# A change to a kernel

A Trainium2 kernel in raw Bass. Each change is traced through the code before it is run; then its result is given, and at the end why.

## The inputs

From the reference program:

~~~python
D_MODEL = 1024
BATCH = 1
SEQ = 512
DEPTH = 1
A_HEADS = 8
A_HEAD_DIM = 64
A_WIDTH = A_HEADS * A_HEAD_DIM
DILATED_PATTERNS = ((128, 1), (512, 4), (2048, 16))
BAND_BLOCK = 128
REL_BUCKETS = 32
REL_MAX_DIST = 2048
M_HEADS = 8
M_NOPE = 64
M_ROPE = 32
M_V = 64
M_Q_LORA = 768
M_KV_LORA = 256
M_WIDTH = M_HEADS * M_V
ROPE_THETA = 10000.0
Q_BLOCK = 128
D_FF = -(-8 * D_MODEL // (3 * 256)) * 256
N_MOD = 6
EPS = 1e-6
NEG_INF = -1e30
IN_SIZES = (3 * A_WIDTH, M_Q_LORA, M_KV_LORA, M_ROPE, D_MODEL, D_MODEL)
IN_WIDTH = 3 * A_WIDTH + M_Q_LORA + M_KV_LORA + M_ROPE + 2 * D_MODEL
IN_SPLIT_POINTS = (3 * A_WIDTH,
                   3 * A_WIDTH + M_Q_LORA,
                   3 * A_WIDTH + M_Q_LORA + M_KV_LORA,
                   3 * A_WIDTH + M_Q_LORA + M_KV_LORA + M_ROPE,
                   3 * A_WIDTH + M_Q_LORA + M_KV_LORA + M_ROPE + D_MODEL)
DEPTH_2 = 2
GRID_W = 64
CTX_LEN = 256
MIX_WIDTH = D_MODEL
FOURIER_WIDTH = MIX_WIDTH // 4
F_OFF = 0
def setup_inputs(seed=0):
    out = dict(first_inputs(seed))
    for name, value in second_inputs(seed + 1).items():
        if name != "x":
            out[name + "_2"] = value
    return out
def setup_inputs(seed=0):
    import zlib
    import numpy as np
    out = dict(_drawn_inputs(seed))
    spreads = {}
    factors = {'rel_bias': 3.728,
     'b_ada': 2.903,
     'g_mix': 8.0,
     'g_q_lora': 8.0,
     'g_kv_lora': 8.0,
     'g_ffn': 3.269,
     'ctx_2': 4.459,
     'norm1_g_2': 8.0,
     'norm2_g_2': 6.864,
     'q_norm_g_2': 8.0,
     'k_norm_g_2': 8.0}
    for name, (base, spread) in spreads.items():
        noise = np.random.default_rng([zlib.crc32(name.encode()), seed]).standard_normal(out[name].shape)
        drawn = base * np.exp(spread * noise) if base else spread * noise
        out[name] = __import__('jax').numpy.asarray(drawn.astype(out[name].dtype))
    for name, factor in factors.items():
        out[name] = (out[name] * factor).astype(out[name].dtype)
    return out
~~~

## The kernel

This version passes the check below. Parts that the changes do not touch are left out, as marked.

~~~python
from contextlib import ExitStack
import numpy as np
import concourse.bass as bass
from concourse import mybir
NCONST = 11
P = 128
D = 1024
DC = D // P
T, TC = 512, 4
C, CC = 256, 2
A = T + C
AC = TC + CC
EPS = 1e-6
NEG = -1e30
HA, HD = 8, 64
HM, NOPE, ROPE, MV = 8, 64, 32, 64
# ... lines 17 to 22 left out
LAYERS = 2
HQ, HKV, HB = 4, 2, 128
NE = 16
CAPX, CAPC = 2 * T // NE, 2 * C // NE
# ... lines 27 to 33 left out
AX = mybir.AxisListType.X
# ... lines 35 to 56 left out
        self.slots, self.at, self.pos = slots, {}, 0
        self.used = [0] * slots
        self.body = None
    def add(self, stage, n=1):
        for i in range(n):
            s = self.pos % self.slots
            self.at[(stage, i)] = [s, self.used[s], 0]
            if self.body is not None:
                self.body.append((stage, i))
            self.used[s] += 1
            self.pos += 1
# ... lines 68 to 71 left out
        self.body, self.before = [], list(self.used)
# ... lines 73 to 81 left out
SET = {"x": dict(n=CAPX, parts=P // CAPX, w=D * CAPX // P, tok=T, tc=TC, t0=0, at=0),
       "c": dict(n=CAPC, parts=P // CAPC, w=D * CAPC // P, tok=C, tc=CC, t0=TC, at=T)}
def plan():
    b, r = Ring(BANKS), Ring(SLOTS)
    def side(stage, t):
        for s in SIDE_AT.get((stage, t), ()):
            n, j = SIDE[s]
            if j == 0 and n > 0:
# ... lines 90 to 101 stand in the diff
    for t in range(2):
        r.add(("va", t)); b.add(("va", t), TC); side("va", t)
    def attn(tag, heads, qi, segs, kc):
        b.add((tag, "S", 0), qi * segs)
        for h in range(heads):
            if h + 1 < heads:
                b.add((tag, "S", h + 1), qi * segs)
            b.add((tag, "T", h), kc)
            b.add((tag, "O", h))
# ... lines 111 to 139 left out
    for i in range(LAYERS):
        sets = SETS[i]
# ... lines 142 to 154 left out
        for s in sets:
            nk = A if s == "x" else C
            attn((i, s), HQ, SET[s]["tc"], 2 if s == "x" else 1, nk // P)
        for t in range(4):
            r.add((i, "out", t)); b.add((i, "out", t), 2 * len(sets))
# ... lines 160 to 166 stand in the diff
            b.at[((i, "ht"), k)] = b.next_step()
        b.add((i, "posT"))
        def gather(e):
# ... lines 170 to 201 left out
def constants():
# ... lines 203 to 211 left out
    count = (delta >= 0) * ((delta <= 128) * 1 + (delta % 4 == 0) * 1 + (delta % 16 == 0) * 1)
# ... lines 213 to 231 left out
    row, col = (n // 64).astype(np.float32), (n % 64).astype(np.float32)
# ... lines 233 to 250 left out
        for m, at in ((T, 0), (C, T)):
# ... lines 252 to 257 left out
def build(nc, I, out):
    bank_plan, ring_plan = plan()
    with ExitStack() as ctx:
# ... lines 261 to 267 left out
        HT = sb("HT", [P, DC, A])
        WN = 22016
        W = sb("W", [P, WN])
        acc = sb("acc", [P, 2, D])
        inv = sb("inv", [P, 512])
        ident, ones = sb("ident", [P, P]), sb("ones", [P, 512])
# ... lines 274 to 278 left out
        wr = sb("wr", [P, LAYERS, DC, NE])
# ... lines 280 to 286 left out
        stat = sb("stat", [P, 6, 2, TC])
        freq = sb("freq", [P, 2])
        relT = sb("relT", [P, HA])
        rev_dram = nc.dram_tensor("rev_bias", (HA, RL), F32).ap()
        full = [sem(f"bank_full{i}") for i in range(BANKS)]
        free = [sem(f"bank_free{i}") for i in range(BANKS)]
        loaded = [sem(f"tile_loaded{i}") for i in range(SLOTS)]
        used = [sem(f"tile_used{i}") for i in range(SLOTS)]
# ... lines 295 to 301 stand in the diff
        class Counts:
            def __init__(self, own=None):
                self.own, self.n = own, 0
                self.seen, self.it, self.per, self.given = {}, None, {}, {}
            def grown(self, value, per):
                return value if self.it is None else self.it * per + value
            def next(self, name, k=1):
                self.seen[name] = self.seen.get(name, 0) + k
                return S[name], self.grown(self.seen[name], self.per.get(name, 0))
            def stepped(self):
                self.n += 1
                return S[self.own]
            def steps(self):
                return S[self.own], self.grown(self.n, self.per.get(self.own, 0))
# ... lines 316 to 332 left out
            def bank(self, stage, i=0):
                return ps[bank_plan.at[(stage, i)][0]]
            def fills(self, stage, i=0):
                return full[bank_plan.at[(stage, i)][0]]
            def freed(self, stage, i=0):
                return free[bank_plan.at[(stage, i)][0]]
            def full(self, stage, i=0):
                s, u, per = bank_plan.at[(stage, i)]
                return full[s], self.grown(u + 1, per)
            def read(self, stage, i=0, before=False, after=0):
                s, u, per = bank_plan.at[(stage, i)]
                v = u + 1 - (per if before else 0) + (per * (after - 1) if after else 0)
                assert v > 0
                return free[s], self.grown(v, per)
            def free(self, stage, i=0, after=()):
                s, u, per = bank_plan.at[(stage, i)]
                want = {s: (u, per)}
                for stage2, i2, before in after:
                    s2, u2, per2 = bank_plan.at[(stage2, i2)]
                    u2 += 1 - (per2 if before else 0)
                    want[s2] = (max(u2, want.get(s2, (0, 0))[0]), per2)
                return [(free[s2], self.grown(u2, per2)) for s2, (u2, per2) in want.items() if u2 > 0]
# ... lines 355 to 364 left out
            def spent(self, stage, i=0):
                s, u, per = ring_plan.at[(stage, i)]
                return used[s], self.grown(u + 1, per)
# ... lines 368 to 371 left out
        QKA, VA = wv(4096, 8, T), wv(8192, TC, 512)
        QM, KM, VM = wv(4096, HM, T), wv(8192, HM, T), wv(12288, TC, 512)
        CQ, CKV = wv(14336, 6, T), wv(17408, 2, T)
        P1 = wv(14336, 8, 512)
        PT1 = wv(18432, 4, 512)
        MB = wv(20480, 2, 512)
        MASK = MB[:, 0:1, :]
# ... lines 379 to 384 left out
        ctok = W[:, 4096:4096 + 2 * D].rearrange("p (t d) -> p t d", d=D)
# ... lines 386 to 388 left out
        RTMP = wv(19456, 2, T)
# ... lines 390 to 392 left out
        QKB = wv(3072, 6, A)
# ... lines 394 to 401 left out
        P2 = wv(9216, 2 * TC, A)
        PT2 = wv(15360, AC, 512)
        HTOK = wv(0, AC, D)
        LG = wv(6144, AC, NE)
# ... lines 406 to 409 left out
        AT = W[0:NE, 6656:6656 + A]
        MK = W[0:NE, 7424:7424 + A]
        RK = W[0:NE, 8192:8192 + A]
        at = 9472
# ... lines 414 to 429 left out
        def _(sp):
            me = Counts()
            def put(stage, i, src, dst):
                for tile_used, count in me.vacant(stage, i):
                    sp.wait_ge(tile_used, count)
                sp.dma_start(dst(me.slot(stage, i)), src).then_inc(me.landed(stage, i)[0], 16)
# ... lines 436 to 438 left out
            def rows(w, k0, c0=0, n=D):
                return w[k0 * P:(k0 + 2) * P, c0:c0 + n].rearrange("(k p) n -> p k n", p=P), \
                    (lambda t: t[:, 0:2 * n].rearrange("p (k n) -> p k n", k=2))
            def side(stage, t):
                for s in SIDE_AT.get((stage, t), ()):
                    n, j = SIDE[s]
                    blk, v, _ = VECTORS[n]
# ... lines 446 to 451 stand in the diff
            w_in = I["w_in"][0]
            for t in range(4):
# ... lines 454 to 500 left out
            for t in range(TC):
                sp.wait_ge(*me.next("fin_ready", 1))
                sp.dma_start(out[0, t * P:(t + 1) * P, :], HTOK[:, t, :]).then_inc(S["out_stored"], 16)
            sp.wait_ge(S["out_stored"], 16 * TC)
        @block.gpsimd
        def _(pool):
            me = Counts()
            k = 0
            pool.wait_ge(S["rows_loaded"], 16 * (len(ROWS) + 1))
            for t in range(TC):
                pool.dma_start(xtok[:, t, :], I["x"][0, t * P:(t + 1) * P, :]).then_inc(S["tok_loaded"], 16)
            for t in range(CC):
                pool.dma_start(ctok[:, t, :], I["ctx_2"][0, t * P:(t + 1) * P, :]).then_inc(S["tok_loaded"], 16)
            for dst, src in ((perm[:, :], I["perm1"]), (iota[:, :], I["iota"]), (flip[:, :], I["flip"]), (ONEHOT, I["onehot"]),
                             (LNC, I["lncount"]), (freq[NOPE:QK, :], I["ropecol"]),
                             (dft64[:, :], I["dft64"]),
                             (wp[:, 0], I["w_pool_2"][0].rearrange("(g h) c d -> (h c) g d", h=2)),
                             (wp[:, 1], I["w_pool_2"][1].rearrange("(g h) c d -> (h c) g d", h=2)),
                             (wr[:, 0], I["w_router_2"][0].rearrange("(k p) n -> p k n", p=P)),
                             (wr[:, 1], I["w_router_2"][1].rearrange("(k p) n -> p k n", p=P))):
                pool.dma_start(dst, src).then_inc(S["consts_loaded"], 16)
                k += 1
            assert k == NCONST
            pool.wait_ge(*me.next("rev_ready"))
            pool.dma_start(rev_dram, REV).then_inc(S["rev_stored"], 16)
            pool.wait_ge(S["rev_stored"], 16)
            for h in range(HA):
                if h >= 2:
                    pool.wait_ge(S["smax_ready"], TC * (h - 1))
                src = bass.AP(rev_dram.tensor, h * RL, [[1, P], [1, 512]])
                pool.dma_start(MB[:, h % 2, :], src).then_inc(S[f"bias_loaded{h % 2}"], 16)
            pool.wait_ge(S["smax_ready"], TC * HA)
            pool.dma_start(MASK[:, 0, :], I["causal"]).then_inc(S["mask_loaded"], 16)
            pool.wait_ge(S["merged"], 1)
            pool.dma_start(rope[:, :, :].rearrange("p a b -> p (a b)"), I["axial"]).then_inc(S["axial_loaded"], 16)
# ... lines 536 to 543 left out
        def _(act):
# ... lines 545 to 547 left out
            for name, n in ROWS:
                src = I[name]
                dst = prow[r % P:r % P + n, r // P, :]
                act.dma_start(dst, src).then_inc(S["rows_loaded"], 16)
                r += n
            act.dma_start(POSI[NOPE:QK, :], I["positions"].to_broadcast([ROPE, T])).then_inc(S["pos_loaded"], 16)
            act.dma_start(relT[0:BUCKETS, :], I["rel_bias"].rearrange("h b -> b h"),
                          allow_slow_non_contiguous=True).then_inc(S["pos_loaded"], 16)
            def norm(*streams):
# ... lines 557 to 560 left out
                for n, cnt, src, sq, iv, b, dst, stands in streams:
                    act.wait_ge(*me.next("ms_ready"))
                    act.activation(iv, iv, ACT.Sqrt).then_inc(S["inv_ready"], 1)
                for n, cnt, src, sq, iv, b, dst, stands in streams:
                    if b is not None:
# ... lines 566 to 589 stand in the diff
                        exps(h + 1)
                    for kc in range(kc_n):
                        q0 = P * kc if causal else 0
                        act.wait_ge(*me.full((tag, "T", h), kc))
                        b = me.bank((tag, "T", h), kc)
                        act.activation(ptbuf[:, kc, q0:P * qi_n], b[:, q0:P * qi_n], ACT.Copy).then_inc(
                            me.freed((tag, "T", h), kc), 1)
            act.wait_ge(*me.next("pcol_ready"))
# ... lines 598 to 600 left out
            for c in range(DC):
                act.wait_ge(*me.full("xin", 2 * c))
                b = me.bank("xin", 2 * c)
                act.activation(XC[:, c, 0:T], b[:, :], ACT.Copy).then_inc(me.freed("xin", 2 * c), 1)
                act.wait_ge(*me.full("xin", 2 * c + 1))
                b = me.bank("xin", 2 * c + 1)
                act.activation(XC[:, c, T:A], b[:, 0:C], ACT.Copy).then_inc(me.freed("xin", 2 * c + 1), 1)
# ... lines 608 to 611 left out
            act.wait_ge(*me.next("ang_ready"))
            act.activation(rope[NOPE:QK, 1, :], ANG[NOPE:QK, 2, :], ACT.Sin).then_inc(S["sincos_ready"], 1)
            act.wait_ge(*me.next("ang_ready"))
# ... lines 615 to 620 left out
            for t in range(4):
                for j in range(2):
                    act.wait_ge(*me.full(("uq", t), j))
                    b = me.bank(("uq", t), j)
# ... lines 625 to 631 stand in the diff
                        act.wait_ge(*me.next("merged"))
                    for k in range(2):
                        act.wait_ge(*me.full(("merge", t), 4 * j + 2 * k + 1))
# ... lines 635 to 637 left out
            act.wait_ge(*me.next("merged"))
# ... lines 639 to 648 left out
            for i in range(LAYERS):
# ... lines 650 to 659 left out
                for t in (2, 3, 4):
                    for k in range(in_banks(i, t)):
                        ch, a0, n = next(units)
# ... lines 663 to 683 left out
                for s in sets:
                    n, a0 = SET[s]["tok"], SET[s]["at"]
                    for k in range(SET[s]["tc"]):
                        act.wait_ge(*me.full((i, "f1", s), k))
                        b = me.bank((i, "f1", s), k)
                        act.activation(UB[:, k, :], b[:, :], ACT.Copy).then_inc(me.freed((i, "f1", s), k), 1)
                    for f in range(2):
                        act.wait_ge(*me.full((i, "f2", s), f))
                        b = me.bank((i, "f2", s), f)
                        act.activation(FR[:, f, a0:a0 + n], b[:, 0:n], ACT.Copy).then_inc(me.freed((i, "f2", s), f), 1)
                    for f in range(2):
                        act.wait_ge(*me.full((i, "f3", s), f))
                        b = me.bank((i, "f3", s), f)
                        act.activation(HT[:, f, a0:a0 + n], b[:, 0:n], ACT.Copy).then_inc(me.freed((i, "f3", s), f), 1)
                for s in sets:
                    attn((i, s), HQ, SET[s]["tc"], A if s == "x" else C, (A if s == "x" else C) // P, P2, PT2, False,
                         float(np.float32(HB ** -0.5)))
                out_of = lambda c, k: me.read((i, "out", c // 2), len(sets) * (c % 2) + k)
                streams = [(T, DC, x1, lambda c: SQX[:, c, 0:T], inv[:, :], lambda c: mod2[:, i, 0, 3, c:c + 1], hx,
                            lambda c: out_of(c, 0)),
# ... lines 704 to 709 stand in the diff
                act.activation(lg, lg, ACT.Exp).then_inc(S["ex_ready"], 1)
                for k in range(2 * na):
                    act.wait_ge(*me.full((i, "ht"), k))
                    b = me.bank((i, "ht"), k)
                    act.activation(HTOK[:, k // 2, 512 * (k % 2):512 * (k % 2) + 512], b[:, :], ACT.Copy).then_inc(
                        me.freed((i, "ht"), k), 1)
                def turn(e, par):
                    for s in sets:
# ... lines 718 to 720 left out
                        act.activation(E["XS" + s][:, par * w:(par + 1) * w], b[:, 0:w], ACT.Copy).then_inc(
# ... lines 722 to 747 left out
        def _(dve):
# ... lines 749 to 783 left out
            def ada(stage, j_tile, j, csets):
                dve.wait_ge(*me.landed(stage, j_tile))
                tile = me.slot(stage, j_tile).rearrange("p (k n) -> p k n", k=2)
                for kk in range(2):
                    kc = 2 * j + kk
                    for s, c0 in enumerate(csets):
                        col = cond[:, c0 + kc:c0 + kc + 1]
                        if kc == 0:
                            ins = v.tensor_scalar(acc[:, s, :], tile[:, kk, :], col, None, ALU.mult)
                        else:
                            dve.wait_ge(*me.steps())
                            ins = v.scalar_tensor_tensor(acc[:, s, :], tile[:, kk, :], col, acc[:, s, :],
# ... lines 796 to 858 left out
            for dst, turn_, shift in ((2, 0.0, 0.0), (3, 0.25, float(np.pi / 2))):
# ... lines 860 to 872 left out
                v.scalar_tensor_tensor(ANG[R_, dst, :], ANG[R_, 1, :], -C3, ANG[R_, dst, :],
                                                ALU.mult, ALU.add).then_inc(me.stepped(), 1)
                dve.wait_ge(*me.steps())
                v.tensor_scalar(ANG[R_, dst, :], ANG[R_, dst, :], shift, 3.1415925, ALU.add, ALU.min).then_inc(me.stepped(), 1)
                dve.wait_ge(*me.steps())
                v.tensor_scalar(ANG[R_, dst, :], ANG[R_, dst, :], -3.1415925, None, ALU.max)\
                    .then_inc(S["ang_ready"], 1)
            dve.wait_ge(*me.next("sincos_ready", 2))
            v.tensor_scalar(rope[R_, 1, :], rope[R_, 1, :], freq[R_, 1:2], None, ALU.mult).then_inc(me.stepped(), 1)
            for t in range(4):
                for j in range(2):
                    dve.wait_ge(*me.full(("qk", t), j))
                    b = me.bank(("qk", t), j)
                    ins = v.tensor_scalar(QKA[:, 2 * t + j, :], b[:, :], HD ** -0.5, None, ALU.mult) if t < 2 \
                        else v.tensor_copy(QKA[:, 2 * t + j, :], b[:, :])
                    ins.then_inc(me.freed(("qk", t), j), 1)
                side("qk", t)
            for t in range(2):
                for k in range(TC):
                    dve.wait_ge(*me.full(("va", t), k))
# ... lines 893 to 899 stand in the diff
                        n = P * (qi + 1) if causal else nk
                        part = lambda k: stat[:, k, h % 2, qi:qi + 1]
                        for sg in range(segs):
                            dve.wait_ge(*me.full((tag, "S", h), qi * segs + sg))
                            b = me.bank((tag, "S", h), qi * segs + sg)
                            w = min(n, 512 * sg + 512) - 512 * sg
                            if scale == 1.0:
                                v.reduce_max(part(0), b[:, 0:w], AX, negate=True).then_inc(S["smax_ready"], 1)
                            else:
                                v.reduce_max(part((3, 5)[sg]), b[:, 0:w], AX).then_inc(me.stepped(), 1)
                        if scale != 1.0:
                            dve.wait_ge(*me.steps())
                            other = part(5) if segs == 2 else part(3)
                            v.tensor_scalar(part(0), part(3), other, -scale, ALU.max, ALU.mult).then_inc(
                                S["smax_ready"], 1)
                def divide(h):
                    for qi in range(qi_n):
                        n = P * (qi + 1) if causal else nk
                        row = pbuf[:, TC * (h % 2) + qi, 0:n]
                        for sg in range(segs):
                            dve.wait_ge(*me.read((tag, "S", h), qi * segs + sg))
                        if segs == 2:
                            v.tensor_tensor(stat[:, 1, h % 2, qi:qi + 1], stat[:, 1, h % 2, qi:qi + 1],
                                            stat[:, 4, h % 2, qi:qi + 1], ALU.add).then_inc(me.stepped(), 1)
                            dve.wait_ge(*me.steps())
                        v.reciprocal(stat[:, 2, h % 2, qi:qi + 1], stat[:, 1, h % 2, qi:qi + 1]).then_inc(
                            me.stepped(), 1)
                        dve.wait_ge(*me.steps())
# ... lines 928 to 959 stand in the diff
                        rows(h + 1)
                    dve.wait_ge(*me.full((tag, "O", h)))
# ... lines 962 to 968 stand in the diff
                    dve.wait_ge(*me.full(("cq", t), j))
                    b = me.bank(("cq", t), j)
# ... lines 971 to 986 left out
            def rotate(rng, src, dst, bankname, i, n, sig):
# ... lines 988 to 994 left out
                ins = v.tensor_tensor(dst, RTMP[rng, 0, 0:n], RTMP[rng, 1, 0:n], ALU.add)
# ... lines 996 to 998 left out
                else:
                    ins.then_inc(me.signs(sig), 1)
# ... lines 1001 to 1011 left out
            for h in range(HM):
# ... lines 1013 to 1015 left out
            for k in range(TC):
                dve.wait_ge(*me.full("vm", k))
# ... lines 1018 to 1025 stand in the diff
                    for k in range(2):
                        dve.wait_ge(*me.full(("merge", t), 4 * j + 2 * k))
                        b = me.bank(("merge", t), 4 * j + 2 * k)
                        dve.wait_ge(*me.read(("merge", t), 4 * j + 2 * k + 1))
                        v.tensor_tensor(GS[:, 2 + k, :], b[:, :], GS[:, k, :], ALU.mult).then_inc(
# ... lines 1031 to 1033 left out
                    v.tensor_tensor(MERGED[:, 2 * t + j, :], GS[:, 2, :], GS[:, 3, :], ALU.add)\
                        .then_inc(S["merged"], 1)
                    dve.wait_ge(S["merged"], 2 * t + j + 1)
            def add_back(stage, i, c, gate, s):
# ... lines 1038 to 1041 left out
                v.scalar_tensor_tensor(xs, b[:, 0:o["tok"]], gate[:, c:c + 1], xs, ALU.mult, ALU.add).then_inc(
# ... lines 1043 to 1062 left out
            for i in range(LAYERS):
# ... lines 1064 to 1071 left out
                for t in (2, 3, 4):
                    for k in range(in_banks(i, t)):
                        ch, a0, n = next(units)
# ... lines 1075 to 1096 left out
                for s in sets:
                    o = SET[s]
                    n, a0 = o["tok"], o["at"]
# ... lines 1100 to 1103 left out
                    for g in range(2):
# ... lines 1105 to 1118 left out
                        dve.wait_ge(*me.steps())
                        v.tensor_tensor(d, d, invcount[:, g, a0:a0 + n], ALU.mult).then_inc(me.stepped(), 1)
                        dve.wait_ge(*me.steps())
                        v.tensor_tensor(d, d, PB[:, g, a0:a0 + n], ALU.subtract).then_inc(S["pd_ready"], 1)
                    for g in range(2):
# ... lines 1124 to 1126 left out
                        v.tensor_scalar(HT[:, 2 + g, a0:a0 + n], b[:, 0:n], pcol[:, c0:c0 + 1], None,
                                                   ALU.mult)\
                            .then_inc(me.freed((i, "pw", s), g), 1)
                for s in sets:
                    for g in range(2):
                        dve.wait_ge(*me.read((i, "pw", s), g))
                        dve.wait_ge(*me.read((i, "f3", s), g))
# ... lines 1134 to 1140 stand in the diff
                    for j in range(2):
                        for k, s in enumerate(sets):
                            add_back((i, "out", t), len(sets) * j + k, 2 * t + j, mod2[:, i, k, 2, :], s)
                norm(*[((i, "n2x"), T, DC, D, x1, lambda c: ac2[:, i, 0, 1, c:c + 1], hx, inv[:, :], "scaled"),
                       ((i, "n2c"), C, DC, D, xc, lambda c: ac2[:, i, 1, 1, c:c + 1], hc, ivc, "scaled")][:len(sets)])
                dve.wait_ge(*me.own_signs("scaled"))
                v.memset(PA[:, :, :], -1.0).then_inc(me.stepped(), 1)
                for s in sets:
# ... lines 1149 to 1160 stand in the diff
                v.tensor_tensor(LG[:, 0:na, :], LG[:, 0:na, :], bc(0), ALU.subtract).then_inc(S["lg_ready"], 1)
                dve.wait_ge(*me.next("ex_ready"))
                v.reduce_sum(L1[:, 1, 0:na], LG[:, 0:na, :], AX).then_inc(me.stepped(), 1)
                dve.wait_ge(*me.steps())
                v.reciprocal(L1[:, 2, 0:na], L1[:, 1, 0:na]).then_inc(me.stepped(), 1)
                dve.wait_ge(*me.steps())
                v.tensor_tensor(LG[:, 0:na, :], LG[:, 0:na, :], bc(2), ALU.mult).then_inc(me.stepped(), 1)
                dve.wait_ge(*me.steps())
                v.tensor_copy(PA[:, 0:NE, AC:AC + na], LG[:, 0:na, :].rearrange("p a e -> p e a"))\
                    .then_inc(S["aff_ready"], 1)
                for k, s in enumerate(sets):
                    o = SET[s]
                    a0, n = o["at"], o["tok"]
                    dve.wait_ge(*me.full((i, "aT"), k))
                    b = me.bank((i, "aT"), k)
                    v.tensor_copy(AT[:, a0:a0 + n], b[0:NE, 0:n]).then_inc(me.freed((i, "aT"), k), 1)
                    dve.wait_ge(*me.read((i, "aT"), k))
                    for _ in range(o["n"] // 8):
                        v.max(TOP, AT[:, a0:a0 + n]).then_inc(me.stepped(), 1)
# ... lines 1180 to 1269 left out
        def _(pe):
            me = Counts()
            spent = []
            def mm(o, l, r, start, stop):
                ins = nc.tensor.matmul(o, l, r, start=start, stop=stop)
                if spent and not stop:
                    ins.then_inc(me.used_up(*spent.pop(0)), 1)
                return ins
            def tr(o, src, idt, inner=False):
                ins = nc.tensor.transpose(o, src, idt)
# ... lines 1280 to 1290 left out
            def mod_mm(stage, sets):
                for bank_free, count in me.free(stage):
                    pe.wait_ge(bank_free, count)
                b = me.bank(stage)
                for s in range(sets):
                    for c in range(DC):
                        last = mm(b[:, s * DC + c:s * DC + c + 1], acc[:, s, c * P:(c + 1) * P], ones[:, 0:1],
                                  True, True)
                last.then_inc(me.fills(stage), 1)
# ... lines 1300 to 1305 left out
            def norm(stage, n, cnt, sq):
# ... lines 1307 to 1309 left out
                for c in range(cnt):
                    pe.wait_ge(*me.next("sq_ready"))
                    last = mm(b[:, 0:n], ones[:, 0:P], sq(c), c == 0, c == cnt - 1)
                last.then_inc(me.fills(stage), 1)
# ... lines 1314 to 1316 left out
            def dense(stage, t, c0, m, rhs, k=DC, width=None, o=None, fresh=None):
# ... lines 1318 to 1321 left out
                for kc in range(k):
                    if fresh is not None:
                        pe.wait_ge(*me.next(fresh))
                    r = rhs(kc)
                    oo = b[0:m, 0:width] if o is None else o(b)
# ... lines 1327 to 1334 stand in the diff
                    pe.wait_ge(bank_free, count)
                b = me.bank("xin", 2 * c)
                for t in range(TC):
                    last = nc.tensor.transpose(b[:, t * P:(t + 1) * P], xtok[:, t, c * P:(c + 1) * P], ident[:, :])
                last.then_inc(me.fills("xin", 2 * c), 1)
                for bank_free, count in me.free("xin", 2 * c + 1):
                    pe.wait_ge(bank_free, count)
                b = me.bank("xin", 2 * c + 1)
                for t in range(CC):
                    last = nc.tensor.transpose(b[:, t * P:(t + 1) * P], ctok[:, t, c * P:(c + 1) * P], ident[:, :])
# ... lines 1345 to 1350 stand in the diff
            pe.wait_ge(S["pos_loaded"], 32)
            for k, (c0, n) in enumerate(((0, 512), (512, RL - 512))):
                for bank_free, count in me.free("rel", k):
                    pe.wait_ge(bank_free, count)
                b = me.bank("rel", k)
                mm(b[0:HA, 0:n], relT[0:BUCKETS, :], ONEHOT[:, c0:c0 + n], True, True).then_inc(me.fills("rel", k), 1)
# ... lines 1357 to 1362 left out
            for t in range(2):
                w = tile(("va", t), DC, 256)
                for k in range(TC):
                    for bank_free, count in me.free(("va", t), k):
                        pe.wait_ge(bank_free, count)
                    b = me.bank(("va", t), k)
                    for kc in range(DC):
                        last = mm(b[:, 0:256], HT[:, kc, k * P:(k + 1) * P], w[:, kc, :], kc == 0, kc == DC - 1)
# ... lines 1371 to 1377 stand in the diff
                        pe.wait_ge(S[f"bias_loaded{h % 2}"], 16 * (h // 2 + 1))
                    for qi in range(qi_n):
                        n = P * (qi + 1) if causal else nk
                        for sg in range(segs):
                            k0, k1 = 512 * sg, min(n, 512 * sg + 512)
# ... lines 1383 to 1389 stand in the diff
                scores(0)
                for h in range(heads):
                    if h + 1 < heads:
                        scores(h + 1)
                    pe.wait_ge(*me.next("p_ready", qi_n))
                    for kc in range(kc_n):
                        for bank_free, count in me.free((tag, "T", h), kc):
                            pe.wait_ge(bank_free, count)
                        b = me.bank((tag, "T", h), kc)
                        for qi in range(kc if causal else 0, qi_n):
                            last = nc.tensor.transpose(b[:, P * qi:P * qi + P],
                                                       pbuf[:, TC * (h % 2) + qi, P * kc:P * kc + P], ident[:, :])
                        last.then_inc(me.fills((tag, "T", h), kc), 1)
                    for bank_free, count in me.free((tag, "O", h)):
                        pe.wait_ge(bank_free, count)
                    b = me.bank((tag, "O", h))
                    for kc in range(kc_n):
                        q0 = P * kc if causal else 0
                        pe.wait_ge(*me.read((tag, "T", h), kc))
                        last = mm(o(b, h)[:, q0:P * qi_n], v_(h, kc), ptbuf[:, kc, q0:P * qi_n],
                                  kc == 0, kc == kc_n - 1)
                    last.then_inc(me.fills((tag, "O", h)), 1)
            def hp(h):
                return slice((h % 2) * 64, (h % 2) * 64 + 64)
# ... lines 1414 to 1453 left out
            for h in range(HM):
# ... lines 1455 to 1458 left out
                mm(b[0:QK, :], perm[0:QK, 0:QK], QM[0:QK, h, :], True, True).then_inc(me.fills("qr", h), 1)
            w = tile(("ukv", 0), 2, 1024)
            pe.wait_ge(*me.next("lat_ready", 2))
            for h in range(HM):
                dense(("kn", h), w, P * h, NOPE, lambda kc: CKV[:, kc, :], 2)
            for k in range(TC):
# ... lines 1465 to 1470 left out
                last.then_inc(me.fills("vm", k), 1)
            spent.append((("ukv", 0),))
            side("ukv", 0)
            for h in range(HM):
                pe.wait_ge(*me.read("kn", h))
            for k in range(TC):
# ... lines 1477 to 1487 stand in the diff
            for half in range(2):
                ua, ub = tile(("upa", half), 4, 512), tile(("upb", half), 4, 512)
# ... lines 1490 to 1504 left out
            pe.wait_ge(*me.next("merged", DC))
# ... lines 1506 to 1540 left out
            for i in range(LAYERS):
# ... lines 1542 to 1584 left out
                for s in sets:
                    o = SET[s]
                    n, a0, tc = o["tok"], o["at"], o["tc"]
# ... lines 1588 to 1634 left out
                for s in sets:
                    o = SET[s]
                    a0 = o["at"]
                    kb = 0 if s == "x" else T
                    attn((i, s), HQ, o["tc"], A if s == "x" else C, (A if s == "x" else C) // P, P2, PT2, False,
                         lambda h, qi, a0=a0: QKB[:, h, a0 + qi * P:a0 + (qi + 1) * P],
                         lambda h, k0, k1, kb=kb: QKB[:, HQ + h // 2, kb + k0:kb + k1],
# ... lines 1642 to 1649 left out
                for t in range(4):
                    w = tile((i, "out", t), DC, 256)
                    for j in range(2):
                        for k, s in enumerate(sets):
                            dense(((i, "out", t), len(sets) * j + k), w, P * j, P, hx if s == "x" else hc,
                                  width=SET[s]["tok"])
                    spent.append(((i, "out", t),))
                for s in sets:
# ... lines 1658 to 1675 stand in the diff
                    b = me.bank((i, "ht"), k)
                    for c in range(4):
                        last = nc.tensor.transpose(b[:, c * P:(c + 1) * P],
                                                   HT[:, 4 * (k % 2) + c, k // 2 * P:(k // 2 + 1) * P], ident[:, :])
                    last.then_inc(me.fills((i, "ht"), k), 1)
                for k in range(HT_FIRST):
                    by_tokens(k)
                pe.wait_ge(*me.next("aff_ready"))
                for j, s in enumerate(sets):
# ... lines 1685 to 1689 left out
                        last = nc.tensor.transpose(b[0:NE, k * P:(k + 1) * P], LG[:, o["t0"] + k, :], ident[:, :])
                    last.then_inc(me.fills((i, "aT"), j), 1)
# ... lines 1692 to 1833 left out
~~~

## The check

Each version is built for the chip and then run in the instruction-level simulator with its race detector on. The run must end, and the outputs must be finite and agree with the reference within bounds. A version can fail by a data race, a semaphore race, a deadlock, NaN or inf, wrong values, a read of memory that it has not written, or a refusal by the build. The simulator fills memory that was never written with NaN and refuses most reads of bytes that still belong to an earlier tile.

## Change 1, to the kernel above

~~~diff
--- before.py
+++ after.py
@@ -90,12 +90,11 @@
                 b.add(("mod", n - 1))
             r.add(("side", s))
     b.add("par", 2)
-    r.add(("ada", 0), 4)
-    b.add(("adamod", 0))
     b.add("xin", 2 * DC)
     b.add("n1")
-    r.add(("ada", 1), 4)
-    b.add(("adamod", 1))
+    for v in (0, 1):
+        r.add(("ada", v), 4)
+        b.add(("adamod", v))
     b.add("rel", 2)
     for t in range(4):
         r.add(("qk", t)); b.add(("qk", t), 2); side("qk", t)
@@ -160,7 +159,8 @@
         for s in sets:
             b.add((i, "n2" + s))
         na = AC if i == 0 else TC
-        b.add((i, "lg"), na)
+        b.add((i, "lgT"), len(sets))
+        b.add((i, "lg"))
         b.add((i, "ht"), HT_FIRST)
         b.add((i, "aT"), len(sets))
         for k in range(HT_FIRST, 2 * na):
@@ -295,7 +295,7 @@
         names = ("rows_loaded tok_loaded consts_loaded pos_loaded axial_loaded rev_stored bias_loaded0 "
                  "bias_loaded1 mask_loaded ones_ready pcol_ready cond_ready x_ready rev_ready ang_ready sincos_ready "
                  "sq_ready lat_ready ms_ready inv_ready scaled h_ready acol_ready qn_ready "
-                 "q_ready smax_ready exp_ready p_ready merged pd_ready lg_ready ex_ready aff_ready "
+                 "q_ready smax_ready p_ready merged pd_ready lg_ready ex_ready aff_ready "
                  "a_ready tok_ready sel_ready fin_ready out_stored dve_step kb_ready").split()
         S = {n: sem(n) for n in names}
         xtok = HT[:, :, :].rearrange("p c t -> p (c t)").rearrange("p (t d) -> p t d", d=D)
@@ -446,6 +446,7 @@
                     w = I["w_ada"][0] if blk == "b1" else I["ada_w_2"][blk]
                     put(("side", s), 0, *rows(w, 2 * j, v * D))
             sp.wait_ge(S["rows_loaded"], 16 * (len(ROWS) + 1))
+            sp.wait_ge(S["tok_loaded"], 16 * (TC - 1))
             for v in (0, 1):
                 for j in range(4):
                     put(("ada", v), j, *rows(I["w_ada"][0], 2 * j, v * D))
@@ -566,24 +567,19 @@
                         for c in range(cnt):
                             act.wait_ge(*me.next("scaled"))
                             act.activation(dst(c), dst(c), ACT.Identity, bias=b(c)).then_inc(S["h_ready"], 1)
-            def attn(tag, heads, qi_n, nk, kc_n, pbuf, ptbuf, causal, scale=None):
+            def attn(tag, heads, qi_n, nk, kc_n, pbuf, ptbuf, causal, scale):
                 segs = 2 if nk > 512 else 1
                 def exps(h):
                     for qi in range(qi_n):
                         act.wait_ge(*me.next("smax_ready"))
                         n = P * (qi + 1) if causal else nk
-                        if scale is not None:
-                            for sg in range(segs):
-                                k0, k1 = 512 * sg, min(n, 512 * sg + 512)
-                                b = me.bank((tag, "S", h), qi * segs + sg)
-                                act.activation(pbuf[:, TC * (h % 2) + qi, k0:k1], b[:, 0:k1 - k0], ACT.Exp,
-                                               bias=stat[:, 0, h % 2, qi:qi + 1], scale=scale,
-                                               accum_out=stat[:, (1, 4)[sg], h % 2, qi:qi + 1]).then_inc(
-                                    me.freed((tag, "S", h), qi * segs + sg), 1)
-                            continue
-                        row = pbuf[:, TC * (h % 2) + qi, 0:n]
-                        act.activation(row, row, ACT.Exp, bias=stat[:, 0, h % 2, qi:qi + 1],
-                                       accum_out=stat[:, 1, h % 2, qi:qi + 1]).then_inc(S["exp_ready"], 1)
+                        for sg in range(segs):
+                            k0, k1 = 512 * sg, min(n, 512 * sg + 512)
+                            b = me.bank((tag, "S", h), qi * segs + sg)
+                            act.activation(pbuf[:, TC * (h % 2) + qi, k0:k1], b[:, 0:k1 - k0], ACT.Exp,
+                                           bias=stat[:, 0, h % 2, qi:qi + 1], scale=scale,
+                                           accum_out=stat[:, (1, 4)[sg], h % 2, qi:qi + 1]).then_inc(
+                                me.freed((tag, "S", h), qi * segs + sg), 1)
                 exps(0)
                 for h in range(heads):
                     if h + 1 < heads:
@@ -625,7 +621,7 @@
                     act.activation(QM[0:QK, 2 * t + j, :], b[0:QK, :], ACT.Copy,
                                               scale=float(np.float32(QK ** -0.5)))\
                         .then_inc(me.freed(("uq", t), j), 1)
-            attn("M", HM, TC, T, TC, P1, PT1, True)
+            attn("M", HM, TC, T, TC, P1, PT1, True, 1.0)
             for t in range(4):
                 for j in range(2):
                     if t or j:
@@ -704,6 +700,11 @@
                            (C, DC, xc, lambda c: SQX[:, c, T:A], ivc, lambda c: mod2[:, i, 1, 3, c:c + 1], hc,
                             lambda c: out_of(c, 1))]
                 norm(*streams[:len(sets)])
+                for j, s in enumerate(sets):
+                    a0, n = SET[s]["at"], SET[s]["tok"]
+                    act.wait_ge(*me.full((i, "lgT"), j))
+                    b = me.bank((i, "lgT"), j)
+                    act.activation(AT[:, a0:a0 + n], b[0:NE, 0:n], ACT.Copy).then_inc(me.freed((i, "lgT"), j), 1)
                 act.wait_ge(*me.next("lg_ready"))
                 na = AC if i == 0 else TC
                 lg = LG[:, 0:na, :].rearrange("p a b -> p (a b)")
@@ -893,7 +894,7 @@
                     b = me.bank(("va", t), k)
                     v.tensor_copy(VA[:, k, 256 * t:256 * t + 256], b[:, 0:256]).then_inc(me.freed(("va", t), k), 1)
                 side("va", t)
-            def attn(tag, heads, qi_n, nk, kc_n, pbuf, causal, addtile, scale, dst):
+            def attn(tag, heads, qi_n, nk, kc_n, pbuf, causal, scale, dst):
                 segs = 2 if nk > 512 else 1
                 def maxima(h):
                     for qi in range(qi_n):
@@ -928,32 +929,8 @@
                         v.tensor_scalar(row, row, stat[:, 2, h % 2, qi:qi + 1], None, ALU.mult)\
                             .then_inc(S["p_ready"], 1)
                 def rows(h):
-                    if addtile is None:
-                        maxima(h)
-                        divide(h)
-                        return
-                    for qi in range(qi_n):
-                        n = P * (qi + 1) if causal else nk
-                        row = pbuf[:, TC * (h % 2) + qi, :]
-                        for sg in range(segs):
-                            k0, k1 = 512 * sg, min(n, 512 * sg + 512)
-                            dve.wait_ge(*me.full((tag, "S", h), qi * segs + sg))
-                            b = me.bank((tag, "S", h), qi * segs + sg)
-                            ins = v.tensor_tensor(row[:, k0:k1], b[:, 0:k1 - k0],
-                                                  addtile(h)[:, 512 - n:512], ALU.add)
-                            ins.then_inc(me.freed((tag, "S", h), qi * segs + sg), 1)
-                        for sg in range(segs):
-                            dve.wait_ge(*me.read((tag, "S", h), qi * segs + sg))
-                        v.reduce_max(stat[:, 0, h % 2, qi:qi + 1], row[:, 0:n], AX, negate=True)\
-                            .then_inc(S["smax_ready"], 1)
-                    for qi in range(qi_n):
-                        n = P * (qi + 1) if causal else nk
-                        row = pbuf[:, TC * (h % 2) + qi, 0:n]
-                        dve.wait_ge(*me.next("exp_ready"))
-                        v.reciprocal(stat[:, 2, h % 2, qi:qi + 1], stat[:, 1, h % 2, qi:qi + 1]).then_inc(me.stepped(), 1)
-                        dve.wait_ge(*me.steps())
-                        v.tensor_scalar(row, row, stat[:, 2, h % 2, qi:qi + 1], None, ALU.mult)\
-                            .then_inc(S["p_ready"], 1)
+                    maxima(h)
+                    divide(h)
                 rows(0)
                 for h in range(heads):
                     if h + 1 < heads:
@@ -962,7 +939,7 @@
                     b = me.bank((tag, "O", h))
                     d, p0, pn = dst(h)
                     v.tensor_copy(d, b[p0:p0 + pn, 0:P * qi_n]).then_inc(me.freed((tag, "O", h)), 1)
-            attn("A", HA, TC, T, TC, P1, True, None, 1.0,
+            attn("A", HA, TC, T, TC, P1, True, 1.0,
                  lambda h: (OA[(h % 2) * 64:(h % 2) * 64 + 64, h // 2, :], (h % 2) * 64, 64))
             for t in range(3):
                 for j in range(2):
@@ -1018,8 +995,7 @@
                 b = me.bank("vm", k)
                 v.tensor_copy(VM[:, k, :], b[:, :]).then_inc(me.freed("vm", k), 1)
             side("ukv", 0)
-            dve.wait_ge(S["mask_loaded"], 16)
-            attn("M", HM, TC, T, TC, P1, True, lambda h: MASK[:, 0, :], None,
+            attn("M", HM, TC, T, TC, P1, True, 1.0,
                  lambda h: (OB[(h % 2) * 64:(h % 2) * 64 + 64, h // 2, :], (h % 2) * 64, 64))
             for t in range(4):
                 for j in range(2):
@@ -1134,7 +1110,7 @@
                         dve.wait_ge(*me.read((i, "f2", s), g))
                 for s in sets:
                     o = SET[s]
-                    attn((i, s), HQ, o["tc"], A if s == "x" else C, (A if s == "x" else C) // P, P2, False, None,
+                    attn((i, s), HQ, o["tc"], A if s == "x" else C, (A if s == "x" else C) // P, P2, False,
                          float(np.float32(HB ** -0.5)),
                          lambda h, a0=o["at"], n=o["tok"]: (HT[:, 4 + h, a0:a0 + n], 0, P))
                 for t in range(4):
@@ -1149,12 +1125,11 @@
                     v.memset(E["Y" + s], 0.0).then_inc(me.stepped(), 1)
                     v.memset(E["PT" + s], 0.0).then_inc(me.stepped(), 1)
                 na = AC if i == 0 else TC
-                for k in range(na):
-                    dve.wait_ge(*me.full((i, "lg"), k))
-                    b = me.bank((i, "lg"), k)
-                    v.tensor_copy(LG[:, k, :], b[:, 0:NE]).then_inc(me.freed((i, "lg"), k), 1)
-                for k in range(na):
-                    dve.wait_ge(*me.read((i, "lg"), k))
+                dve.wait_ge(*me.full((i, "lg")))
+                b = me.bank((i, "lg"))
+                v.tensor_copy(LG[:, 0:na, :], b[:, 0:na * NE].rearrange("p (a b) -> p a b", a=na)).then_inc(
+                    me.freed((i, "lg")), 1)
+                dve.wait_ge(*me.read((i, "lg")))
                 v.reduce_max(L1[:, 0, 0:na], LG[:, 0:na, :], AX).then_inc(me.stepped(), 1)
                 dve.wait_ge(*me.steps())
                 bc = lambda k: L1[:, k, 0:na].unsqueeze(2).to_broadcast([P, na, NE])
@@ -1327,8 +1302,6 @@
                     last = mm(oo, t[:, kc, c0:c0 + m], r, kc == 0, kc == k - 1)
                 last.then_inc(me.fills(*stage), 1)
                 return last
-            pe.wait_ge(*me.spent(("ada", 0), 3))
-            mod_mm(("adamod", 0), 1)
             pe.wait_ge(S["tok_loaded"], 16 * AC)
             for c in range(DC):
                 for bank_free, count in me.free("xin", 2 * c):
@@ -1345,6 +1318,8 @@
                 last.then_inc(me.fills("xin", 2 * c + 1), 1)
             h1 = lambda c: HT[:, c, 0:T]
             norm("n1", T, DC, h1)
+            pe.wait_ge(*me.spent(("ada", 0), 3))
+            mod_mm(("adamod", 0), 1)
             pe.wait_ge(*me.spent(("ada", 1), 3))
             mod_mm(("adamod", 1), 1)
             pe.wait_ge(S["consts_loaded"], 16 * NCONST)
@@ -1371,7 +1346,7 @@
                     last.then_inc(me.fills(("va", t), k), 1)
                 spent.append((("va", t),))
                 side("va", t)
-            def attn(tag, heads, qi_n, nk, kc_n, pbuf, ptbuf, causal, q, k, v_, o, bias=None):
+            def attn(tag, heads, qi_n, nk, kc_n, pbuf, ptbuf, causal, q, k, v_, o, bias=None, mask=None):
                 segs = 2 if nk > 512 else 1
                 def scores(h):
                     if bias is not None:
@@ -1383,7 +1358,9 @@
                             for bank_free, count in me.free((tag, "S", h), qi * segs + sg):
                                 pe.wait_ge(bank_free, count)
                             b = me.bank((tag, "S", h), qi * segs + sg)
-                            last = mm(b[:, 0:k1 - k0], q(h, qi), k(h, k0, k1), True, bias is None)
+                            last = mm(b[:, 0:k1 - k0], q(h, qi), k(h, k0, k1), True, bias is None and mask is None)
+                            if mask is not None:
+                                last = mm(b[:, n - P:n], ident[:, :], mask, False, True)
                             if bias is not None:
                                 last = mm(b[:, 0:n], flip[:, :], bias(h)[:, 512 - n:512], False, True)
                             last.then_inc(me.fills((tag, "S", h), qi * segs + sg), 1)
@@ -1477,11 +1454,12 @@
                 pe.wait_ge(*me.read("vm", k))
             pe.wait_ge(*me.next("kb_ready"))
             pe.wait_ge(*me.next("q_ready", HM))
+            pe.wait_ge(S["mask_loaded"], 16)
             attn("M", HM, TC, T, TC, P1, PT1, True,
                  lambda h, qi: QM[0:QK, h, qi * P:(qi + 1) * P],
                  lambda h, k0, k1: KM[0:QK, h, k0:k1],
                  lambda h, kc: VM[:, kc, h * 64:h * 64 + 64],
-                 lambda b, h: b[hp(h), :])
+                 lambda b, h: b[hp(h), :], mask=MASK[:, 0, 384:512])
             for h in range(HM):
                 pe.wait_ge(*me.read(("A", "O", h)))
                 pe.wait_ge(*me.read(("M", "O", h)))
@@ -1658,18 +1636,24 @@
                     a0, n = SET[s]["at"], SET[s]["tok"]
                     norm((i, "n2" + s), n, DC, lambda c: SQX[:, c, a0:a0 + n])
                 na = AC if i == 0 else TC
-                for k in range(na):
-                    for bank_free, count in me.free((i, "lg"), k):
+                for j, s in enumerate(sets):
+                    a0, n = SET[s]["at"], SET[s]["tok"]
+                    for bank_free, count in me.free((i, "lgT"), j):
                         pe.wait_ge(bank_free, count)
-                for s in sets:
+                    b = me.bank((i, "lgT"), j)
                     for kc in range(DC):
                         pe.wait_ge(*me.next("h_ready"))
-                        for k in range(SET[s]["t0"], SET[s]["t0"] + SET[s]["tc"]):
-                            b = me.bank((i, "lg"), k)
-                            last = mm(b[:, 0:NE], HT[:, kc, k * P:(k + 1) * P], wr[:, i, kc, :],
-                                      kc == 0, kc == DC - 1)
-                            if kc == DC - 1:
-                                last.then_inc(me.fills((i, "lg"), k), 1)
+                        last = mm(b[0:NE, 0:n], wr[:, i, kc, :], HT[:, kc, a0:a0 + n], kc == 0, kc == DC - 1)
+                    last.then_inc(me.fills((i, "lgT"), j), 1)
+                for bank_free, count in me.free((i, "lg")):
+                    pe.wait_ge(bank_free, count)
+                b = me.bank((i, "lg"))
+                for j, s in enumerate(sets):
+                    pe.wait_ge(*me.read((i, "lgT"), j))
+                for k in range(na):
+                    last = nc.tensor.transpose(b[:, k * NE:(k + 1) * NE], AT[:, k * P:(k + 1) * P],
+                                               ident[0:NE, 0:NE])
+                last.then_inc(me.fills((i, "lg")), 1)
                 def by_tokens(k):
                     for bank_free, count in me.free((i, "ht"), k):
                         pe.wait_ge(bank_free, count)
~~~

### Trace

1. Hunks in order.
   - Plan: banks become `xin`, `n1`, `adamod0`, `adamod1`. The tile ring order stays `ada0`, `ada1`.
   - Plan: `lg` shrinks from `na` banks to one, after one or two `lgT` banks.
   - Names: `exp_ready` goes.
   - SP: new `sp.wait_ge(S["tok_loaded"], 16 * (TC - 1))` before the `ada` loads.
   - ACT: `attn` always takes its scores from PSUM, M uses scale 1.0, and `AT` is filled from `lgT`.
   - DVE: the add-tile path and its `mask_loaded` wait go, and `lg` becomes one copy.
   - PE: `adamod0` moves behind `n1`, M scores add a mask matmul, and logits are made transposed and turned back.

2. Bank order against PE order. PE runs 16 `xin` fills, `norm("n1", ...)`, `mod_mm(("adamod", 0), 1)`, then `adamod1`, as planned. `n1` waits for `sq_ready`. The ACT stream tuples carry `src`, `sq` and `stands`, which points to ACT making the squares, and ACT's printed waits there are `pcol_ready` and the `xin` banks. The DVE lines around the first norm (796 to 858) are left out, so whether any of them ties `sq_ready` to `adamod0` cannot be read. No printed line forms a cycle.

3. `acc` under the move. `pe.wait_ge(*me.spent(("ada", 0), 3))` still precedes the read of `acc[:, 0]`, so PE sees the finished sum. The guard before `ada1` overwrites it lies in omitted DVE lines; nothing printed breaks it.

4. The new SP wait. The value is 16 * (4 - 1) = 48. Who increments `tok_loaded`? Pool issues four loads of `xtok[:, t, :]` and two of `ctok[:, t, :]`, each `.then_inc(S["tok_loaded"], 16)`, with no wait between them. All six can be in flight together, with a final value of 96.
   - Which increments bring the count to 48? In issue order they would be tokens 0, 1 and 2. The Trainium skill's DMA page says that a DMA's 16 increments come from up to 16 independent engines, that completion across DMAs is not ordered by issue, and that DMAs in flight on one semaphore can fill an intermediate count between them. So 48 may come from tokens 0, 1, 3, from a context load, or from shares of all six.
   - PE's wait is `16 * AC` = 96, the total, which only all six can meet. `rows_loaded` and `consts_loaded` are also awaited at their totals, and the bias loads use `bias_loaded0` and `bias_loaded1` with one load at a time per semaphore. The new wait is the only printed one at a partial count of concurrent DMAs.
   - Does SP use token bytes after it? No: it loads `w_ada` into ring tiles, guarded by `vacant`. The effect is pacing, so no data hazard follows, but the wait itself can be met by different increments. This stands as a semaphore race.
   - Could it hang? Pool's loads follow `rows_loaded`, which does not depend on `ada` tiles, so 48 is always reached.

5. Mask matmul. `causal` was formerly sliced `[:, 512 - n:512]`, so its last 128 columns line up with `b[:, n - P:n]`. For qi = 0, n = 128 the target is 0:128; for qi = 3, n = 512 it is 384:512. The product `ident.T @ mask` is the mask itself, [128,128]. The score matmul has start True and stop False over columns 0:n, so its bits are set and the second matmul adds. Earlier columns received the rest of the mask row before; that they are zero follows from causality, though the contents of `causal` are not printed.

6. Mask bytes. Pool loads `MASK` after `smax_ready` reaches 32, when PE has finished the last A scores. `pe.wait_ge(S["mask_loaded"], 16)` precedes M's `attn`, which closes the read; DVE no longer touches it.

7. The `spent` list. With stop now False, the first M score matmul pops `("ukv", 0)` if it is still pending, where a PV matmul would have done so. Every reader of that tile is earlier on PE, and the skill's TensorE page says matmuls complete in program order. The release is sound.

8. ACT writing P1 for M. P1 spans 14336 to 18432, over CQ and CKV. ACT waits `smax_ready`, raised by DVE only after an S bank is full, which comes after PE's last use of CQ and CKV and after DVE's rotations. One increment per qi gives 32 for M against ACT's 32 `next` calls. `divide` waits `me.read((tag, "S", h), ...)`, the increment on ACT's exp, so `accum_out` is ready. For head h+1, ACT has already copied T of h-1, so PE is done with that half of P1.

9. Logits. `lgT`: lhsT `wr[:, i, kc, :]` is [128,16], rhs [128,512] or [128,256], output 16 rows in one bank. ACT reads PSUM legally into `AT`, 6656 to 7424. That region overlaps QKB (3072 to 7680), whose PE reads precede the full `lgT`. LG ends at 6240, HTOK at 6144.

10. Turning back. PE waits `me.read((i, "lgT"), j)` for each set, then transposes [16,128] blocks with `ident[0:NE, 0:NE]`: k = 0 to columns 0:16, k = 5 to 80:96; in layer 1 the last is k = 3. Each column DVE reads is written. DVE's copy waits full `lg`, and its later overwrite of `AT` waits full `aT`, behind those transposes on PE. ACT issues both sets' `h_ready` before waiting `lgT`, so no cycle appears. The plan's order `lgT`, `lg`, `ht`, `aT` matches PE.

11. Forecast. The attention and router rewrites close on their waits. The one fault found is the wait for 48 on `tok_loaded` among six unordered DMAs: present on every schedule as a wait that several sets of increments can satisfy, and met near the start. It is harmless to the data, so the expected failure is a report of a semaphore race. The doubt left is whether loads from one queue count as ordered, which the skill denies, plus the omitted DVE prologue.

Verdict before the run: it fails with a semaphore race (chance of passing: 36 in 100).

### Result

The version failed with a semaphore race.

~~~text
SemaphoreRace: SP (I-54) waits for semaphore $129 tok_loaded >= 48, which can be met by Pool (I-626) (incremented it to 16), Pool (I-627) (incremented it to 32), Pool (I-628) (incremented it to 48) and also by Pool (I-629) (incremented it to 64), Pool (I-630) (incremented it to 80), Pool (I-631) (incremented it to 96): on hardware the wait may pass after either.
~~~

## Trying a fix

Step 4 found it. SP (I-54) is the new wait for 48; Pool (I-626) to (I-628) are tokens 0 to 2, (I-629) token 3, (I-630) and (I-631) the `ctok` loads. A repair must await 96, the total, as PE does; that keeps the pacing.

~~~diff
--- before.py
+++ after.py
@@ -447,5 +447,5 @@
                     put(("side", s), 0, *rows(w, 2 * j, v * D))
             sp.wait_ge(S["rows_loaded"], 16 * (len(ROWS) + 1))
-            sp.wait_ge(S["tok_loaded"], 16 * (TC - 1))
+            sp.wait_ge(S["tok_loaded"], 16 * AC)
             for v in (0, 1):
                 for j in range(4):
~~~

With `AC` = 6 the wait asks for 96, which needs every increment of all six loads, so no other set can meet it. Pool issues them after `rows_loaded` alone, and they need no `ada` tile, so the later wait should not deadlock. The remaining risk is a second fault in the left-out DVE prologue, around `acc` and `sq_ready`, or in the router's rewritten lines, hidden by the first report. Chance of passing: 86 in 100.

The patched version passed the check.

The run confirms that the total of 96 removes the ambiguity and that no second fault showed in the check; the patched version was not run on a chip. The patch cures the fault, but the `ada` loads lose their overlap with the last three token and context loads. "A repair must await 96" is too strong: a semaphore of their own for the first three loads, awaited at 48, would name them too.

## Why change 1 failed

The rule is from the Trainium skill's DMA page: DMAs in flight on one semaphore can fill an intermediate count between them. A total, or a count that is otherwise ordered, names the loads that have landed.

Before the change the only printed wait for tokens was PE's, at the full total `16 * AC`, and no token wait was printed for SP.

On a chip the failing wait could pass after any mix of loads. SP then fills ring tiles guarded by `vacant`, its output stores at the end wait for `fin_ready`, and PE still waits for 96 before reading tokens. By the code the data would be unharmed; a chip run is not run.

The trace in hindsight. Step 4 decided it, and its count of the increments holds. The result settles the doubt whether these loads, issued from one queue, count as ordered for the wait on their shared semaphore: they do not. Steps 2 and 3 left the DVE prologue open. The trace named no second fault, and the patched version keeps the `lgT`, `mask` and `adamod` rewrites unchanged, so the check accepts them together with the new wait.

To carry over. When a wait is added on a semaphore that several DMAs in flight share, compare its value with the sum of all their increments: a lower value does not say which loads have landed, even if they come from one queue, unless the increments it leaves out are ordered after the wait or after those it counts.
